# A change to a kernel

A Trainium2 kernel in raw Bass. Each change is traced through the code before it is run; then its result is given, and at the end why.

## The inputs

From the reference program:

~~~python
D_MODEL = 1024
BATCH = 1
SEQ = 1024
DEPTH = 1
GRID_W = 64
CTX_LEN = 256
EPS = 1e-6
ROPE_THETA = 10000.0
Q_BLOCK = 128
BRANCH_WIDTH = D_MODEL // 2
N_BRANCH = 3
DA_HEADS = 4
DA_V_DIM = BRANCH_WIDTH // DA_HEADS
DA_QK_DIM = DA_V_DIM // 2
POOL_WINDOWS = (2, 4, 8, 16)
POOL_GROUPS = 4
POOL_GROUP = BRANCH_WIDTH // POOL_GROUPS
WA_HEAD_DIM = 64
WA_HEADS = BRANCH_WIDTH // WA_HEAD_DIM
WA_KV_HEADS = 2
WA_GROUP = WA_HEADS // WA_KV_HEADS
WA_WINDOW = 128
WA_BLOCK = 128
D_FF = ((8 * D_MODEL + 3 * 256 - 1) // (3 * 256)) * 256
IN_SPLITS = (
    DA_HEADS * 2 * DA_QK_DIM,
    DA_HEADS * 2 * DA_QK_DIM,
    DA_HEADS * DA_V_DIM,
    BRANCH_WIDTH,
    WA_HEADS * WA_HEAD_DIM,
    WA_KV_HEADS * WA_HEAD_DIM,
    WA_KV_HEADS * WA_HEAD_DIM,
    N_BRANCH * D_MODEL,
)
kernel_name = 'hybrid_diffattn_pool_swa_adaln_block'
_drawn_inputs = setup_inputs
def setup_inputs(seed: int = 0) -> dict:
    key = jax.random.key(seed)
    ks = jax.random.split(key, 17)
    def nrm(k, shape, s):
        return jax.random.normal(k, shape, jnp.float32) * s
    return {
        'x': nrm(ks[0], (BATCH, SEQ, D_MODEL), 1.0),
        'c': nrm(ks[1], (BATCH, D_MODEL), 1.0),
        'ctx': nrm(ks[2], (BATCH, CTX_LEN, D_MODEL), 1.0),
        'c_ctx': nrm(ks[3], (D_MODEL,), 1.0),
        'w_ada': nrm(ks[4], (DEPTH, D_MODEL, 6 * D_MODEL), 0.5 * D_MODEL ** -0.5),
        'b_ada': nrm(ks[5], (DEPTH, 6 * D_MODEL), 0.02),
        'norm_g': 1.0 + nrm(ks[6], (DEPTH, 4, D_MODEL), 0.02),
        'w_in': nrm(ks[7], (DEPTH, D_MODEL, IN_WIDTH), D_MODEL ** -0.5),
        'da_lambda': nrm(ks[8], (DEPTH, 4, DA_QK_DIM), 0.1),
        'da_subln_g': 1.0 + nrm(ks[9], (DEPTH, DA_V_DIM), 0.02),
        'pool_w': nrm(ks[10], (DEPTH, POOL_GROUPS, POOL_GROUP, POOL_GROUP), POOL_GROUP ** -0.5),
        'pool_scale': 1.0 + nrm(ks[11], (DEPTH, BRANCH_WIDTH), 0.02),
        'wa_sink': nrm(ks[12], (DEPTH, WA_HEADS), 0.5),
        'w_branch': nrm(ks[13], (DEPTH, N_BRANCH, BRANCH_WIDTH, D_MODEL), BRANCH_WIDTH ** -0.5),
        'w_out': nrm(ks[14], (DEPTH, D_MODEL, D_MODEL), D_MODEL ** -0.5),
        'w_ffn_in': nrm(ks[15], (DEPTH, D_MODEL, 2 * D_FF), D_MODEL ** -0.5),
        'w_ffn_out': nrm(ks[16], (DEPTH, D_FF, D_MODEL), D_FF ** -0.5),
    }
def setup_inputs(seed=0):
    import zlib
    import numpy as np
    out = dict(_drawn_inputs(seed))
    spreads = {}
    factors = {'norm_g': 4.145, 'da_lambda': 5.024, 'da_subln_g': 8.0, 'pool_scale': 8.0, 'wa_sink': 8.0}
    for name, (base, spread) in spreads.items():
        noise = np.random.default_rng([zlib.crc32(name.encode()), seed]).standard_normal(out[name].shape)
        drawn = base * np.exp(spread * noise) if base else spread * noise
        out[name] = jnp.asarray(drawn.astype(out[name].dtype))
    for name, factor in factors.items():
        out[name] = (out[name] * factor).astype(out[name].dtype)
    return out
~~~

## The kernel

This version passes the check below. Parts that the changes do not touch are left out, as marked.

~~~python
import math
from contextlib import ExitStack
import numpy as np
import concourse.bass as bass
from concourse import mybir
F32 = mybir.dt.float32
F32R = mybir.dt.float32r
BF16 = mybir.dt.bfloat16
ALU = mybir.AluOpType
ACT = mybir.ActivationFunctionType
AX = mybir.AxisListType
P = 128
D = 1024
SEQ = 1024
CTX = 256
TOK = SEQ + CTX
KC = D // P
TL = SEQ // P
TT = TOK // P
HALF = 512
NH = SEQ // HALF
# ... lines 22 to 32 left out
POOL_WINDOWS = (2, 4, 8, 16)
D_FF = ((8 * D + 3 * 256 - 1) // (3 * 256)) * 256
FC = D_FF // P
# ... lines 36 to 45 left out
class Chain:
    def __init__(self, eng, sem, base=0):
        self.eng, self.sem, self.base, self.n = eng, sem, base, 0
# ... lines 49 to 51 left out
    def settle(self):
        self.eng.wait_ge(self.sem, self.base + self.n)
# ... lines 54 to 56 left out
def prepare(nc, sem, banks, io, keep):
    h_hi, h_lo, ident, neg_lam, sub_g = keep["h_hi"], keep["h_lo"], keep["ident"], keep["neg_lam"], keep["sub_g"]
    AW = 256
    ADA, BUFS = 2 * D // AW, 4
    UN = [(c, k) for c in range(3) for k in range(KC)]
    with ExitStack() as ctx:
        sb = lambda n, s, d=F32: ctx.enter_context(nc.sbuf_tensor(n, s, d))
        xt = sb("xt", [P, TT, D])
        ada = [sb(f"ada{j}", [P, KC, AW]) for j in range(BUFS)]
# ... lines 66 to 69 left out
        rows = keep["psum"][0:2, 4 * HALF:8 * HALF]
# ... lines 71 to 83 left out
        ada_in = [sem(f"pr_ada_in{j}") for j in range(BUFS)]
# ... lines 85 to 91 left out
        block = ctx.enter_context(nc.Block())
        @block.sync
        def _(sp):
            for dst, src in ((cond, io["cT"]), (ada_b, io["b_adaT"]), (norm_g, io["norm_gT"]), (ident, io["ident"]),
# ... lines 96 to 100 left out
            cv = io["ctx"].rearrange("(t p) d -> p t d", p=P)
            av = io["w_ada"].rearrange("(k p) n -> p k n", p=P)
            sp.dma_start(xt[:, 0:4, :], xv[:, 0:4, :]).then_inc(x_in[0], 16)
            for j in range(ADA):
                if j >= BUFS:
                    sp.wait_ge(ada_used, j - BUFS + 1)
                sp.dma_start(ada[j % BUFS][:], av[:, :, j * AW:(j + 1) * AW]).then_inc(ada_in[j % BUFS], 16)
# ... lines 108 to 113 left out
        def _(pe):
            pe.wait_ge(silu_ready, 1)
            for j in range(ADA):
                pe.wait_ge(ada_in[j % BUFS], 16 * (j // BUFS + 1))
                for k in range(KC):
                    mm = pe.matmul(rows[:, j * AW:(j + 1) * AW], silu[:, k, :], ada[j % BUFS][:, k, :], start=(k == 0),
# ... lines 120 to 122 left out
            for n in range(2 * KC):
                mm = pe.transpose(banks[4][:, 2 * n:2 * n + 2], row[:, n * P:(n + 1) * P], ident[0:2, 0:2])
            mm.then_inc(ada_turned, 1)
            for u, (c, k) in enumerate(UN):
# ... lines 127 to 129 left out
                for j, t in enumerate(CH[c]):
                    mm = pe.transpose(banks[u % 4][:, j * P:(j + 1) * P], xt[:, t, k * P:(k + 1) * P], ident[:])
# ... lines 132 to 156 left out
        def low_part(eng, u, c, k):
            w, t0 = len(CH[c]) * P, CH[c][0] * P
            eng.wait_ge(hi_ready, u + 1)
            eng.tensor_tensor(h_lo[:, k, t0:t0 + w], full[:, u % 4, 0:w], h_hi[:, k, t0:t0 + w].bitcast(F32),
# ... lines 161 to 167 left out
        def _(v):
# ... lines 169 to 174 left out
            ch.link(v.tensor_tensor(keep["silu_x"][:], cond[:, 0, :], econd[:, 0, :], ALU.mult))
# ... lines 176 to 209 left out
def project(nc, sem, banks, io, keep):
    h_hi, h_lo, ident = keep["h_hi"], keep["h_lo"], keep["ident"]
    with ExitStack() as ctx:
        sb = lambda n, s, d=F32: ctx.enter_context(nc.sbuf_tensor(n, s, d))
# ... lines 214 to 216 left out
        cosT, sinT = sb("cosT", [P, TL, HD]), sb("sinT", [P, TL, HD])
# ... lines 218 to 226 left out
        st_out, v_out = [sem(f"pj_st_out{j}") for j in range(2)], [sem(f"pj_v_out{j}") for j in range(2)]
        def content(kind, t):
            if kind == "q":
                return 0, 6, False
            return (0, 4, True) if t < TL else (P, 2, True)
        def tiles(kind):
            return TL if kind == "q" else TT
        LOOP_KINDS, LAST_KINDS = ("kv", "kv"), ("kv", "q")
        LAST = 2
        def item(it, j, t):
            return (it * 2 + j) * TT + t
        def uses(it, j, t):
            return (it * 2 + j) * (TT // 2) + t // 2
        CR = 2
        block = ctx.enter_context(nc.Block())
        @block.sync
        def _(sp):
            sp.dma_start(cosT[:], io["cosT"]).then_inc(table_in, 16)
            sp.dma_start(sinT[:], io["sinT"]).then_inc(table_in, 16)
            def turn(it, kinds, stacks, more):
                for j, kind in enumerate(kinds):
# ... lines 248 to 250 left out
                    for t in range(tiles(kind)):
                        col, units, has_v = content(kind, t)
                        skip = 4 - units if kind == "kv" else 0
                        if has_v:
                            sp.wait_ge(raw_ready, item(it, j, t) + 1 + 4)
                            sp.dma_start(io["vals"][it * 2 + j, t], raw[t % 2][:, 2 * P:GW]).then_inc(v_out[t % 2], 16)
                        sp.wait_ge(st_ready, item(it, j, t) + 1 + CR)
                        sp.dma_start(stacks(j)[skip:skip + units, :, t * P:(t + 1) * P].rearrange("u p n -> p u n"),
                                     st[t % 2][:, 0:units, :].bitcast(F32)).then_inc(st_out[t % 2], 16)
            with sp.Fori(0, LAST) as it:
                turn(it, LOOP_KINDS, lambda j: io["stacks_da"][it * 2 + j], True)
# ... lines 262 to 270 stand in the diff
                col, units, has_v = content(kind, t)
                bank = banks[(2 * j + t) % 4]
                pe.wait_ge(raw_ready, item(it, j, t) + 1)
                for k in range(KC):
                    if t == 0:
# ... lines 276 to 279 left out
            def turn_units(it, j, t, kind):
# ... lines 281 to 283 left out
                for u in range(units):
                    mm = pe.transpose(banks[4 + 2 * (t % 2) + u // 4][:, (u % 4) * P:(u % 4 + 1) * P],
                                      cut[t % 2][:, u, :, :].rearrange("p a d -> p (a d)").bitcast(F32), ident[:])
# ... lines 287 to 296 left out
            with pe.Fori(0, LAST) as it:
                turn(it, LOOP_KINDS)
            turn(LAST, LAST_KINDS)
        @block.scalar
        def _(act):
            def weight_hi(group, slot, k, landed):
                act.wait_ge(w_in[slot], landed)
                act.activation(w_hi[slot][:, k, :], w_raw[slot][:, k, :], ACT.Copy).then_inc(w_hi_ready, 1)
            def copy_units(it, j, t, kind):
                col, units, has_v = content(kind, t)
                act.wait_ge(turned, item(it, j, t) + 1 + CR)
                act.wait_ge(st_out[t % 2], 16 * uses(it, j, t) + 16)
# ... lines 309 to 315 left out
            def turn(it, kinds, more):
                todo = [(j, t, kind) for j, kind in enumerate(kinds) for t in range(tiles(kind))]
                for i, (j, t, kind) in enumerate(todo):
# ... lines 319 to 321 left out
                    act.wait_ge(v_out[t % 2], 16 * uses(it, j, t if kind == "kv" else 0) + 16)
# ... lines 323 to 331 left out
            for s in range(2):
                act.sem_inc(st_out[s], 16)
                act.sem_inc(v_out[s], 16)
            for k in range(KC):
                weight_hi(0, 0, k, 16)
            with act.Fori(0, LAST) as it:
                turn(it, LOOP_KINDS, True)
            turn(LAST, LAST_KINDS, False)
        def weight_lo(eng, group, slot):
            for k in range(KC):
                eng.wait_ge(w_hi_ready, group * KC + k + 1)
                eng.tensor_tensor(w_lo[slot][:, k, :], w_raw[slot][:, k, :], w_hi[slot][:, k, :].bitcast(F32),
                                  ALU.subtract).then_inc(w_lo_ready, 1)
        @block.gpsimd
        def _(pool):
            pool.wait_ge(w_lo_ready, KC)
            weight_lo(pool, 1, 1)
            with pool.Fori(1, LAST + 1) as it:
# ... lines 350 to 352 left out
        def _(v):
            def cut_tile(ch, it, j, t, kind):
# ... lines 355 to 359 left out
                if t < TL:
# ... lines 361 to 372 left out
            OWN = 2 * (5 * TL + (TT - TL))
# ... lines 374 to 382 left out
            with v.Fori(0, LAST) as it:
                assert turn(it, LOOP_KINDS) == OWN
            turn(LAST, LAST_KINDS)
# ... lines 386 to 393 left out
def features(nc, sem, banks, io, keep):
    h_hi, h_lo, psum = keep["h_hi"], keep["h_lo"], keep["psum"]
    silu_x, A2, B2, gate_row = keep["silu_x"], keep["A2"], keep["B2"], keep["gate_row"]
    G = len(POOL_WINDOWS)
    TILES = G + 3 * KC
    TURNS = 3 * KC // 2
    PAD = max(POOL_WINDOWS) // 2
# ... lines 401 to 403 left out
    with ExitStack() as ctx:
        sb = lambda n, s, d=F32: ctx.enter_context(nc.sbuf_tensor(n, s, d))
# ... lines 406 to 415 left out
        pw = sb("pw", [P, G, P])
        pw_hi, pw_lo = sb("pw_hi", [P, G, P], F32R), sb("pw_lo", [P, G, P], F32R)
        pscale = sb("pscale", [P, G])
        piece = [sb(f"piece{j}", [P, KC, AC]) for j in range(2)]
        brow, grow = (p[:].rearrange("p k n -> p (k n)") for p in piece)
        ones = sb("ones", [P, P])
# ... lines 422 to 426 left out
        gst_ready, gst_out = sem("ft_gst"), [sem(f"ft_gst_out{j}") for j in range(2)]
        upad_clear, u_ready, u_used, pooled, pool_done, yb_ready = (sem(f"ft_{n}") for n in
                                                        ("clear", "u", "u_used", "pooled", "pool_done", "yb"))
        yb_out, piece_used, ada_ready, dve = sem("ft_yb_out"), sem("ft_piece_used"), sem("ft_ada"), sem("ft_dve")
        pw_ready, rows_done, row_used = sem("ft_pw"), sem("ft_rows"), sem("ft_row_used")
        gates = io["gates"].rearrange("i m p n -> (i m) p n")
        block = ctx.enter_context(nc.Block())
        @block.sync
        def _(sp):
# ... lines 436 to 444 left out
            def store_gate(f):
                for n in range(NH):
                    sp.wait_ge(gst_ready, (f - G) * NH + n + 1)
                    sp.dma_start(gates[f - G][:, n * HALF:(n + 1) * HALF], gst[n][:]).then_inc(gst_out[n], 16)
            for g in range(G):
# ... lines 450 to 453 left out
                if g >= 1:
                    sp.wait_ge(yb_ready, g)
                    sp.dma_start(io["yb"][g - 1], yb[:]).then_inc(yb_out, 16)
            def turn(it, pieces, more):
                for j in range(2):
                    f = it * 2 + G + j
# ... lines 460 to 464 left out
            load_w(G + 2, 0)
            sp.wait_ge(yb_ready, G)
            sp.dma_start(io["yb"][G - 1], yb[:]).then_inc(yb_out, 16)
            store_gate(G)
            load_w(G + 3, 1)
            store_gate(G + 1)
            with sp.Fori(1, 1 + A_TURNS) as it:
# ... lines 472 to 477 stand in the diff
                if i:
                    sp.wait_ge(row_used, 2)
                sp.dma_start(brow, io["b_ada"][0:1, (2 + 3 * i) * D:(3 + 3 * i) * D].to_broadcast([P, D])).then_inc(row_in, 16)
                sp.dma_start(grow, io["norm_g"][1 + 2 * i:2 + 2 * i, :].to_broadcast([P, D])).then_inc(row_in, 16)
# ... lines 482 to 490 stand in the diff
                pe.wait_ge(w_lo_ready, f + 1)
                pe.wait_ge(taken, f + 1)
                for k in range(KC):
                    mm = wide_product(pe, [banks[2 * slot + n][:, :] for n in range(NH)],
                                      (w_hi[slot][:, k, :], w_lo[slot][:, k, :]),
                                      [(h_hi[:, k, n * HALF:(n + 1) * HALF], h_lo[:, k, n * HALF:(n + 1) * HALF])
                                       for n in range(NH)], k == 0, k == KC - 1)
                mm.then_inc(acc_done, 1)
            def pool_tile(g):
# ... lines 500 to 504 left out
                wide_product(pe, [banks[4 + n][:, :] for n in range(NH)], (pw_hi[:, g, :], pw_lo[:, g, :]),
                             [(pl_hi[:, n * HALF:(n + 1) * HALF], pl_lo[:, n * HALF:(n + 1) * HALF])
                              for n in range(NH)], True, True).then_inc(pool_done, 1)
            pe.sem_inc(acc_done, 2)
            for f in range(G):
# ... lines 510 to 512 left out
            tile(G, 0)
            pool_tile(G - 1)
            tile(G + 1, 1)
            with pe.Fori(1, TURNS - 1) as it:
                for j in range(2):
                    tile(it * 2 + G + j, j)
            def row_sums(i, first):
                for n in range(NH):
# ... lines 521 to 527 left out
            tile((TURNS - 1) * 2 + G, 0)
            pe.wait_ge(row_used, 1)
            row_sums(1, 4)
            tile((TURNS - 1) * 2 + G + 1, 1)
        @block.scalar
        def _(act):
            def weight_hi(f, slot, landed):
                act.wait_ge(w_in[slot], landed)
                act.wait_ge(acc_done, f + 1)
                act.activation(w_hi[slot][:], w_raw[slot][:], ACT.Copy).then_inc(w_hi_ready, 1)
            def gate(f, slot):
                act.wait_ge(acc_done, f + 3)
                for n in range(NH):
                    act.wait_ge(gst_out[n], 16 * (f - G) + 16)
                    ins = act.activation(gst[n][:], banks[2 * slot + n][:, :], ACT.Sigmoid)
                    ins.then_inc(gst_ready, 1)
                act.wait_ge(gst_ready, (f - G) * NH + NH)
                act.sem_inc(taken, 1)
            act.sem_inc(taken, 2)
            for n in range(NH):
                act.sem_inc(gst_out[n], 16)
# ... lines 549 to 553 left out
            for g in range(G):
# ... lines 555 to 557 left out
                act.activation(upad[:, PAD:PAD + SEQ], psum[:, 2 * HALF * (g % 2):2 * HALF * (g % 2 + 1)],
# ... lines 559 to 562 left out
            def turn(it, more):
                for j in range(2):
                    f = it * 2 + G + j
                    gate(f, j)
                    if more:
                        weight_hi(f + 2, j, 16 * (it + G // 2 + 2))
            with act.Fori(0, TURNS - 1) as it:
                turn(it, True)
            turn(TURNS - 1, False)
        def weight_lo(eng, f, slot):
            eng.wait_ge(w_hi_ready, f + 1)
            eng.tensor_tensor(w_lo[slot][:], w_raw[slot][:], w_hi[slot][:].bitcast(F32), ALU.subtract).then_inc(w_lo_ready, 1)
        @block.gpsimd
        def _(pool):
            pool.wait_ge(w_lo_ready, 2)
            with pool.Fori(1, TILES // 2) as it:
# ... lines 579 to 581 left out
        def _(v):
# ... lines 583 to 592 left out
            def branch(g):
                v.wait_ge(pool_done, g + 1)
                if g:
                    v.wait_ge(yb_out, 16 * g)
                v.tensor_scalar(yb[:], psum[:, 4 * HALF:6 * HALF], pscale[:, g:g + 1], None, ALU.mult).then_inc(yb_ready, 1)
            for g, w in enumerate(POOL_WINDOWS):
                v.wait_ge(u_ready, g + 1)
                src, width, step, i = upad, SEQ + 2 * PAD, 1, 0
                while step < w:
                    dst = win[i]
                    ch.link(v.tensor_tensor(dst[:, 0:width - step], src[:, 0:width - step], src[:, step:width], ALU.add))
                    src, width, step, i = dst, width - step, 2 * step, 1 - i
# ... lines 605 to 614 left out
            branch(G - 1)
            n0 = ch.n
            with v.Fori(0, A_TURNS) as it:
                own = Chain(v, dve, it * (4 * (KC - 1)) + n0)
                for q in range(4):
                    out = acc[:].rearrange("p (a n) -> p a n", n=AC)[:, it * 4 + q, :]
                    v.wait_ge(piece_in[q % 2], it * 32 + 16 * (q // 2) + 16)
                    own.link(v.tensor_scalar(out, piece[q % 2][:, 0, :], silu_x[:, 0:1], None, ALU.mult))
                    for k in range(1, KC):
                        ins = v.scalar_tensor_tensor(out=out, in0=piece[q % 2][:, k, :], scalar=silu_x[:, k:k + 1], in1=out,
# ... lines 625 to 637 left out
                                           op1=ALU.mult))
            for i in range(2):
                v.wait_ge(rows_done, i + 1)
                v.wait_ge(row_in, 32 * (i + 1))
# ... lines 642 to 647 stand in the diff
    for dst, s in ((q[:], src[0:2, :, 0:SEQ]), (k[:], src[2:4])):
        sp.dma_start(dst.bitcast(F32), s.rearrange("s p n -> p s n")).then_inc(landed, 16)
    for a, b in ((0, HD), (HD, 0)):
        sp.dma_start(ks[a:a + HD].bitcast(F32), src[2:4, b:b + HD].rearrange("s p n -> p s n")).then_inc(landed, 16)
    sp.dma_start(val[:], io["vals"][h].rearrange("t p n -> p t n")).then_inc(landed, 16)
# ... lines 653 to 655 left out
def load_window_qk(io, sp, kv, buffers, landed):
    qs, k_st, k_sw = buffers
    k = io["stacks_wa"][2 + kv]
    for dst, a, b in ((k_st, 0, 0), (k_st, HD, HD), (k_sw, 0, HD), (k_sw, HD, 0)):
        for d0, s0, w in ((0, SEQ, CTX), (CTX, 0, SEQ)):
            sp.dma_start(dst[a:a + HD, d0:d0 + w].bitcast(F32), k[b:b + HD, s0:s0 + w]).then_inc(landed, 16)
    for n in range(WA_GROUP):
        h = kv * WA_GROUP + n
        src = io["stacks_wa"][h - 6 if h >= 6 else h + 4]
        sp.dma_start(qs[n // 2][:, n % 2, 0:SEQ].bitcast(F32), src[:, 0:SEQ]).then_inc(landed, 16)
def diff(nc, sem, banks, io, keep):
    psum, ident, neg_lam, o, ss = keep["psum"], keep["ident"], keep["neg_lam"], keep["o"], keep["o_ss"]
    TILES = 2 * TL
    LAG_TURN, LAG_AV = 2, 3
    COLS = [(0, HALF), (HALF, HALF), (2 * HALF, TOK - 2 * HALF)]
    with ExitStack() as ctx:
        sb = lambda n, s, d=F32: ctx.enter_context(nc.sbuf_tensor(n, s, d))
# ... lines 673 to 692 left out
        def slot(it, i, what):
            n = 3 * (i - LAG_TURN) + RING.index(what)
            return n % 2, it * USES + n // 2
        block = ctx.enter_context(nc.Block())
# ... lines 697 to 702 stand in the diff
            sp.wait_ge(av_done, TL * 3)
            load_window_qk(io, sp, 0, window_buffers(keep), keep["qk_in"])
        @block.tensor
        def _(pe):
# ... lines 707 to 710 left out
            def scores(it, i):
                j, t = i // TL, i % TL
# ... lines 713 to 722 left out
            def turn(it, t, i, what):
                b, bank = use(it, i, what)
                for n, k in enumerate(KEYS[what]):
                    mm = pe.transpose(bank[:, n * P:(n + 1) * P], a[t % 2][:, k * P:(k + 1) * P], ident[:])
                return b, mm
            def products(t, bank):
                for k in range(TT):
                    mm = pe.matmul(bank[:, 2 * P:3 * P], at[t % 2][:, k, :], val[t // TL][:, k, :], start=(k == 0), stop=(k == TT - 1))
                return mm
            with pe.Fori(0, 2) as it:
# ... lines 733 to 758 left out
        def _(act):
            def exp(it, i, s):
# ... lines 761 to 764 left out
                act.activation(e[i % 2][s][:], psum[:, 3 * s * HALF:3 * s * HALF + TOK], ACT.Exp, scale=SCALE,
# ... lines 766 to 794 left out
            with act.Fori(0, 2) as it:
# ... lines 796 to 809 left out
        def _(v):
            def maximum(ch, it, i, s):
                v.wait_ge(sc_done[s], it * TILES + i + 1)
                ch.link(v.tensor_reduce(mx[:, s:s + 1], psum[:, 3 * s * HALF:3 * s * HALF + TOK], AX.X, ALU.max))
# ... lines 814 to 830 left out
            with v.Fori(0, 2) as it:
# ... lines 832 to 841 left out
def window(nc, sem, banks, io, keep):
    psum, ident, y_hi, y_lo = keep["psum"], keep["ident"], keep["y_hi"], keep["y_lo"]
    o_da, ss, sub_g = keep["o"], keep["o_ss"], keep["sub_g"]
    UN = 2 * TL
# ... lines 846 to 849 left out
    with ExitStack() as ctx:
        sb = lambda n, s, d=F32: ctx.enter_context(nc.sbuf_tensor(n, s, d))
# ... lines 852 to 861 left out
        on = [sb(f"on{j}", [P, 4, P]) for j in range(2)]
# ... lines 863 to 870 left out
        def tiles_of(u):
            blk = u // 2
            return [0, 1] + [2 + b for b in range(max(blk - 1, 0), min(blk + 2, TL))]
# ... lines 874 to 893 left out
        def ya_part(part, kv, g):
            return part[0][:, bass.ds(kv * 2 + g // NH, 1), g % NH * HALF:(g % NH + 1) * HALF].rearrange("p a q -> p (a q)")
        block = ctx.enter_context(nc.Block())
        @block.sync
        def _(sp):
            def load_v(kv):
                v = io["vals"][DA_HEADS].rearrange("t p (g d) -> g p t d", g=WA_KV)[kv]
                sp.dma_start(val[:, 2:TT, :], v[:, 0:TL, :]).then_inc(v_in, 16)
                sp.dma_start(val[:, 0:2, :], v[:, TL:TT, :]).then_inc(v_in, 16)
# ... lines 903 to 919 left out
        def _(pe):
# ... lines 921 to 941 left out
            def turn(kv, u):
                for s in range(2):
                    pe.wait_ge(exp_done[s], kv * UN + u + 2)
                for part, todo in enumerate(squares(u)):
                    b, bank = use(kv, "turn", u, part)
                    for n, (s, k) in enumerate(todo):
                        mm = pe.transpose(bank[:, n * P:(n + 1) * P], e[u % 2][s][:, k * P:(k + 1) * P], ident[:])
# ... lines 949 to 962 left out
            def out(kv, u):
                pe.wait_ge(o_ready, kv * UN + u + 1)
                b, bank = use(kv, "out", u)
                pe.transpose(bank[:, 0:P], o[u % 2][:].rearrange("p s d -> p (s d)"), ident[:]).then_inc(turned[b], 1)
            def turn_da(kv, g):
                pe.wait_ge(on_ready, kv * GROUPS + g + 1)
                b, bank = use(kv, "da", g)
                for n in range(4):
                    mm = pe.transpose(bank[:, n * P:(n + 1) * P], on[g % 2][:, n, :], ident[:])
                mm.then_inc(turned[b], 1)
            pe.wait_ge(const_ready, 2)
            with pe.Fori(0, WA_KV) as kv:
# ... lines 975 to 986 left out
        def _(act):
            def exp(kv, u, s):
# ... lines 989 to 995 left out
                act.activation(e[u % 2][s][:, 0:keys], psum[:, 2 * s * HALF + CTX:2 * s * HALF + CTX + keys], ACT.Exp, scale=SCALE,
# ... lines 997 to 1014 left out
            act.activation(ident_r[:], ident[:], ACT.Copy).then_inc(const_ready, 1)
# ... lines 1016 to 1021 left out
            with act.Fori(0, WA_KV) as kv:
# ... lines 1023 to 1035 left out
        def _(pool):
# ... lines 1037 to 1044 left out
            with pool.Fori(0, WA_KV) as kv:
# ... lines 1046 to 1052 left out
        def _(v):
            def maximum(ch, kv, u, s):
                keys = len(tiles_of(u)) * P
                v.wait_ge(sc_done[s], kv * UN + u + 1)
                ch.link(v.tensor_reduce(mx[:, s:s + 1], psum[:, 2 * s * HALF + CTX:2 * s * HALF + CTX + keys], AX.X, ALU.max))
# ... lines 1058 to 1106 left out
            with v.Fori(0, WA_KV) as kv:
# ... lines 1108 to 1133 left out
def merge(nc, sem, banks, io, keep):
    y_hi, y_lo, m = keep["y_hi"], keep["y_lo"], keep["m"]
    psum = keep["psum"]
    WN = 3 * BC * P
    with ExitStack() as ctx:
        sb = lambda n, s, d=F32: ctx.enter_context(nc.sbuf_tensor(n, s, d))
# ... lines 1140 to 1149 left out
        block = ctx.enter_context(nc.Block())
        @block.sync
        def _(sp):
            for j in range(2):
                sp.dma_start(g[j][:], gates[j]).then_inc(g_in[j], 16)
            with sp.Fori(0, TURNS - 1) as it:
# ... lines 1156 to 1163 left out
        def _(pe):
            def tile(t, j, phase):
                pe.wait_ge(w_lo_ready, t + 1)
                for i in range(3):
                    r = (3 * phase + i) % 4
                    pe.wait_ge(taken, t * 3 + i + 1)
                    for k in range(BC):
                        mm = wide_product(pe, [banks[2 * r + n] for n in range(NH)],
                                          (w_hi[j][:, i, k, :], w_lo[j][:, i, k, :]),
                                          [(y_hi[i][:, k, n * HALF:(n + 1) * HALF], y_lo[i][:, k, n * HALF:(n + 1) * HALF])
                                           for n in range(NH)], k == 0, k == BC - 1)
                    mm.then_inc(acc_done, 1)
            with pe.Fori(0, TURNS // 2) as it:
# ... lines 1177 to 1179 left out
        def _(act):
            with act.Fori(0, TURNS) as it:
# ... lines 1182 to 1185 left out
        def weight_lo(eng, t, j):
            eng.wait_ge(w_hi_ready, t + 1)
            eng.tensor_tensor(w_lo[j][:], w_raw[j][:], w_hi[j][:].bitcast(F32), ALU.subtract).then_inc(w_lo_ready, 1)
        @block.gpsimd
        def _(pool):
            pool.wait_ge(w_lo_ready, 2)
            with pool.Fori(1, TURNS) as it:
# ... lines 1193 to 1195 left out
        def _(v):
# ... lines 1197 to 1201 left out
            with v.Fori(0, TURNS // 2) as it:
                ch = Chain(v, dve, it * OWN)
                for q in range(4):
# ... lines 1205 to 1207 left out
                    for i in range(3):
                        r = (3 * q + i) % 4
                        v.wait_ge(acc_done, t * 3 + i + 8)
                        ins = v.tensor_tensor(out if i == 0 else tmp[:], psum[:, 2 * r * HALF:2 * (r + 1) * HALF],
# ... lines 1212 to 1220 left out
def residual(nc, sem, banks, io, keep):
    psum, ident, m, h_hi, h_lo = keep["psum"], keep["ident"], keep["m"], keep["h2_hi"], keep["h2_lo"]
    A2, B2, row = keep["A2"], keep["B2"], keep["gate_row"]
    RAW = 4
    with ExitStack() as ctx:
        sb = lambda n, s, d=F32: ctx.enter_context(nc.sbuf_tensor(n, s, d))
# ... lines 1227 to 1234 left out
        x_in, x_out = ([sem(f"rs_{n}{j}") for j in range(2)] for n in ("x_in", "x_out"))
# ... lines 1236 to 1238 left out
        block = ctx.enter_context(nc.Block())
        @block.sync
        def _(sp):
# ... lines 1242 to 1248 left out
            for t in range(TL):
                if t >= 2:
                    sp.wait_ge(x_out[t % 2], 16 * (t // 2))
                    sp.wait_ge(xn_ready, t - 1)
                sp.dma_start(x[t % 2][:], io["x"][t * P:(t + 1) * P, :]).then_inc(x_in[t % 2], 16)
                if t:
                    sp.wait_ge(x_ready, t)
# ... lines 1256 to 1263 stand in the diff
                pe.wait_ge(xn_ready, t + 1)
                if t >= 2:
                    pe.wait_ge(full_ready, KC * (t - 1))
                for k in range(KC):
                    mm = pe.transpose(banks[4 + 2 * (t % 2) + k // 4][:, (k % 4) * P:(k % 4 + 1) * P], xn[:, k * P:(k + 1) * P],
                                      ident[:])
                mm.then_inc(turned, 1)
            for t in range(TL):
# ... lines 1272 to 1274 left out
                for k in range(KC):
                    if t == 0:
                        pe.wait_ge(w_lo_ready, k + 1)
                    for n in range(NH):
# ... lines 1279 to 1284 left out
            turn(TL - 1)
        @block.scalar
        def _(act):
# ... lines 1288 to 1296 left out
            for t in range(TL):
                acc = psum[:, 2 * (t % 2) * HALF:2 * (t % 2 + 1) * HALF]
# ... lines 1299 to 1309 left out
                if t + 2 < TL:
# ... lines 1311 to 1318 left out
        def _(pool):
# ... lines 1320 to 1324 left out
            for t in range(1, TL):
                cut_m(t)
        @block.vector
        def _(v):
# ... lines 1329 to 1334 left out
            for t in range(TL):
                acc = psum[:, 2 * (t % 2) * HALF:2 * (t % 2 + 1) * HALF]
# ... lines 1337 to 1357 left out
def ffn_in(nc, sem, banks, io, keep):
    psum, h_hi, h_lo, f = keep["psum"], keep["h2_hi"], keep["h2_lo"], keep["f"]
    DEPTH = 4
    TURNS = 2 * FC // DEPTH
    with ExitStack() as ctx:
        sb = lambda n, s, d=F32: ctx.enter_context(nc.sbuf_tensor(n, s, d))
# ... lines 1364 to 1366 left out
        act_g = [sb(f"i_act{j}", [P, HALF]) for j in range(2)]
        w_in = keep["i_in"]
        w_hi_ready, w_lo_ready, acc_done, silu_ready, f_ready = (sem(f"fi_{n}") for n in ("w_hi", "w_lo", "acc", "silu", "f"))
        w_ff = io["w_ff"]
# ... lines 1371 to 1376 stand in the diff
                    sp.dma_start(w_raw[j], w_ff[m, j]).then_inc(w_in[j], 16)
            for j in range(2):
                sp.wait_ge(w_lo_ready, 2 * FC - 1 + j)
                sp.dma_start(keep["stage"][j][:], io["w_ffn_out"][j * P:(j + 1) * P, :]).then_inc(keep["u_in"][j], 16)
        @block.tensor
        def _(pe):
            with pe.Fori(0, TURNS) as it:
                for b in range(DEPTH):
# ... lines 1385 to 1387 left out
                    for k in range(KC):
                        mm = wide_product(pe, [banks[2 * b + n] for n in range(NH)],
                                          (w_hi[b % 2][:, k, :], w_lo[b % 2][:, k, :]),
                                          [(h_hi[:, k, n * HALF:(n + 1) * HALF], h_lo[:, k, n * HALF:(n + 1) * HALF])
                                           for n in range(NH)], k == 0, k == KC - 1)
                    mm.then_inc(acc_done, 1)
        @block.scalar
        def _(act):
            def weight_hi(b, slot, landed):
                act.wait_ge(w_in[slot], landed)
                act.wait_ge(acc_done, b + 1)
                act.activation(w_hi[slot][:], w_raw[slot], ACT.Copy).then_inc(w_hi_ready, 1)
            def silu(it, b):
                act.wait_ge(acc_done, it * DEPTH + b + 3)
                for n in range(NH):
# ... lines 1403 to 1412 left out
            with act.Fori(0, TURNS - 1) as it:
                turn(it, True)
            turn(TURNS - 1, False)
        def weight_lo(eng, b, slot):
            eng.wait_ge(w_hi_ready, b + 1)
            eng.tensor_tensor(w_lo[slot][:], w_raw[slot], w_hi[slot][:].bitcast(F32), ALU.subtract).then_inc(w_lo_ready, 1)
        @block.gpsimd
        def _(pool):
            pool.wait_ge(w_lo_ready, 2)
            with pool.Fori(1, FC) as m:
# ... lines 1423 to 1425 left out
        def _(v):
# ... lines 1427 to 1430 left out
            with v.Fori(0, TURNS) as it:
                for b in range(1, DEPTH, 2):
                    v.wait_ge(acc_done, it * DEPTH + b + 3)
                    for n in range(NH):
                        v.wait_ge(silu_ready, it * DEPTH + b + n)
                        v.tensor_tensor(f[:, it * 2 + b // 2, n * HALF:(n + 1) * HALF], banks[2 * b + n], act_g[n][:],
                                        ALU.mult).then_inc(f_ready, 1)
def ffn_out(nc, sem, banks, io, keep):
    psum, f, w_raw, w_in = keep["psum"], keep["f"], keep["stage"], keep["u_in"]
# ... lines 1440 to 1447 stand in the diff
        f_hi, f_lo = ([sb(f"uf_{n}{j}", [P, HALF], F32R) for j in range(BUFS)] for n in ("hi", "lo"))
        y = [sb(f"u_y{t}", [P, D]) for t in range(T)]
        x = [sb(f"u_x{t}", [P, D]) for t in range(T)]
        row = sb("late_row", [P, D])
# ... lines 1452 to 1454 left out
        w_hi_ready, w_lo_ready, f_hi_ready, f_lo_ready, acc_k, acc_done = (
            sem(f"fo_{n}") for n in ("w_hi", "w_lo", "f_hi", "f_lo", "acc_k", "acc"))
        ss_ready, mean_ready, root_ready, y_ready, out_ready, stored, dve = (
            sem(f"fo_{n}") for n in ("ss", "mean", "root", "y", "out", "stored", "dve"))
# ... lines 1459 to 1472 stand in the diff
            return k + c * FC, (q + c * FC) % BUFS
        @block.sync
        def _(sp):
            sp.dma_start(row[:], io["late_row"].to_broadcast([P, D])).then_inc(row_in, 16)
# ... lines 1477 to 1480 left out
            def load_w(c, k, q):
                j = (q + c * FC) % 2
                sp.wait_ge(w_lo_ready, k + (c * FC + 1))
                sp.dma_start(w_raw[j][:], w_out[k + 2 if q < FC - 2 else k + 2 - FC]).then_inc(w_in[j], 16)
            def store(c):
                for t in range(T):
                    sp.wait_ge(out_ready, c * T + t + 1)
                    sp.dma_start(io["out"][(c * T + t) * P:(c * T + t + 1) * P, :], y[t][:]).then_inc(stored, 16)
                    if c + 1 < NH:
# ... lines 1490 to 1493 left out
            with sp.Fori(0, (FC - 2) // 2) as it:
                for q in range(2):
                    load_w(0, it * 2 + q, q)
            for k in range(FC - 2, FC):
# ... lines 1498 to 1501 left out
            with sp.Fori(2, (FC - 2) // 2) as it:
# ... lines 1503 to 1505 left out
            sp.wait_ge(stored, 16 * NH * T)
        @block.tensor
        def _(pe):
            def tile(c, q, t, j):
                for n in range(NH):
                    mm = parts_product(pe, banks[2 * t + n],
                                       (f_hi[j][:, t * P:(t + 1) * P], f_lo[j][:, t * P:(t + 1) * P]),
                                       (w_hi[j][:, n * HALF:(n + 1) * HALF], w_lo[j][:, n * HALF:(n + 1) * HALF]),
                                       q == 0, q == FC - 1)
                return mm
            def step(c, k, q):
                s, j = place(c, k, q)
                if q == FC - 1:
                    return
                pe.wait_ge(w_lo_ready, s + 1)
                pe.wait_ge(f_lo_ready, s + 1)
                if q == FC - 2:
                    pe.wait_ge(w_lo_ready, s + 2)
                    pe.wait_ge(f_lo_ready, s + 2)
                    for t in range(T):
                        tile(c, q, t, j)
                        tile(c, q + 1, t, (j + 1) % BUFS).then_inc(acc_done, 1)
                    pe.wait_ge(acc_done, (c + 1) * T)
                    pe.sem_inc(acc_k, 2)
                    return
                for t in range(T):
                    if c and q == 0:
                        pe.wait_ge(y_ready, (c - 1) * T + t + 1)
                    mm = tile(c, q, t, j)
                mm.then_inc(acc_k, 1)
            halves(pe, step, lambda c: None)
        @block.scalar
        def _(act):
            def cut(c, k, q):
                s, j = place(c, k, q)
                S = q + c * FC
# ... lines 1542 to 1545 left out
            def norms(c):
                for t in range(T):
# ... lines 1548 to 1551 left out
                    act.activation(junk[:], psum[:, 2 * t * HALF:2 * (t + 1) * HALF], ACT.Square,
# ... lines 1553 to 1555 left out
            act.sem_inc(acc_k, BUFS)
# ... lines 1557 to 1572 left out
        def _(v):
            def cut(c, k, q):
                s, j = place(c, k, q)
                v.wait_ge(w_hi_ready, s + 1)
                v.tensor_tensor(w_lo[j][:], w_raw[(q + c * FC) % 2][:], w_hi[j][:].bitcast(F32), ALU.subtract)\
                 .then_inc(w_lo_ready, 1)
            ch = Chain(v, dve)
            def scale(c):
                v.wait_ge(row_in, 16)
                for t in range(T):
# ... lines 1583 to 1590 left out
                    v.scalar_tensor_tensor(out=y[t][:], in0=psum[:, 2 * t * HALF:2 * (t + 1) * HALF], scalar=one, in1=row[:],
                                           op0=ALU.mult, op1=ALU.mult).then_inc(y_ready, 1)
            halves(v, cut, scale)
def tables():
# ... lines 1595 to 1604 left out
    turn = lambda a: np.ascontiguousarray(a.reshape(TL, P, HD).transpose(1, 0, 2))
# ... lines 1606 to 1611 left out
    return {"cosT": turn(cos2), "sinT": turn(sin2), "ident": np.eye(P, dtype=f), "mask": mask.reshape(P, 3 * P),
            "inv_count": inv_count.astype(f)}
def lay_out(x, c, ctx, c_ctx, w_ada, b_ada, norm_g, w_in, da_lambda, da_subln_g, pool_w, pool_scale, wa_sink,
# ... lines 1615 to 1626 left out
    w_ff = a(np.asarray(w_ffn_in)[0].reshape(KC, P, 2, FC, P).transpose(3, 2, 1, 0, 4))
    cT = a(np.stack([np.asarray(c)[0], np.asarray(c_ctx)]).reshape(2, KC, P).transpose(2, 0, 1))
    return {
        "x": a(np.asarray(x)[0]), "ctx": a(np.asarray(ctx)[0]), "cT": cT,
# ... lines 1631 to 1637 left out
SCRATCH = {"stacks_da": [DA_HEADS, 4, P, TOK], "stacks_wa": [10, P, TOK], "vals": [DA_HEADS + 1, TT, P, P],
           "gates": [3, KC, P, SEQ], "yb": [BC, P, SEQ], "x_mid": [TL, P, D], "late_row": [1, D]}
def program(nc, io, upto=99):
    with ExitStack() as ctx:
        lasting = lambda name: ctx.enter_context(nc.semaphore(name))
        taken = []
        def sem(name):
            taken.append(nc.alloc_semaphore(name=name))
            return taken[-1]
# ... lines 1647 to 1653 stand in the diff
        with ExitStack() as first:
            keep["h_hi"] = tensor(first, "h_hi", [P, KC, TOK], F32R)
            keep["h_lo"] = tensor(first, "h_lo", [P, KC, TOK], F32R)
            with ExitStack() as pj:
# ... lines 1658 to 1664 left out
            attention = ctx.enter_context(ExitStack())
# ... lines 1666 to 1673 left out
        keep["o"] = tensor(attention, "o", [P, DA_HEADS * TL, P], F32, "right")
        keep["o_ss"] = tensor(attention, "o_squares", [P, DA_HEADS * TL], F32, "right")
# ... lines 1676 to 1680 left out
        keep["stage"] = [tensor(ctx, f"stage{j}", [P, D]) for j in range(2)]
        for n in ("b_in", "o_in", "i_in", "u_in"):
            keep[n] = [sem(f"{n}{j}") for j in range(2)]
        with ExitStack() as ys, ExitStack() as ms:
# ... lines 1685 to 1693 left out
            with ExitStack() as h2:
# ... lines 1695 to 1699 left out
                keep["f"] = tensor(ctx, "f", [P, FC, SEQ], F32, "right")
# ... lines 1701 to 1718 left out
~~~

## The check

Each version is built for the chip and then run in the instruction-level simulator with its race detector on. The run must end, and the outputs must be finite and agree with the reference within bounds. A version can fail by a data race, a semaphore race, a deadlock, NaN or inf, wrong values, a read of memory that it has not written, or a refusal by the build. The simulator fills memory that was never written with NaN and refuses most reads of bytes that still belong to an earlier tile.

## Change 1, to the kernel above

~~~diff
--- before.py
+++ after.py
@@ -262,9 +262,8 @@
             for j in range(2):
                 sp.dma_start(keep["f_raw"][j][:], io["w_feat"][j]).then_inc(keep["f_in"][j], 16)
             turn(LAST, LAST_KINDS, lambda j: io["stacks_wa"][4 * j:4 * j + 4 + 2 * j], False)
-            for s in range(2):
-                sp.wait_ge(st_out[s], 16 * (uses(LAST, 1, TL) + 1))
-                sp.wait_ge(v_out[s], 16 * (uses(LAST, 1, 0) + 1))
+            keep["stores"] += [(st_out[s], 16 * (uses(LAST, 1, TL) + 1)) for s in range(2)]
+            keep["stores"] += [(v_out[s], 16 * (uses(LAST, 1, 0) + 1)) for s in range(2)]
         @block.tensor
         def _(pe):
             def accumulate(it, j, t, kind):
@@ -472,6 +471,7 @@
                 turn(it, 1, True)
             with sp.Fori(1 + A_TURNS, TURNS - 1) as it:
                 turn(it, 0, True)
+            wait_for_stores(sp, keep)
             load_head(io, sp, 0, keep["head0"], keep["head0_in"])
             sp.wait_ge(ada_ready, 1)
             for i in range(2):
@@ -482,9 +482,7 @@
             turn(TURNS - 1, 0, False)
             sp.wait_ge(row_used, 3)
             sp.dma_start(io["late_row"], upad[0:1, 0:D]).then_inc(yb_out, 16)
-            for n in range(NH):
-                sp.wait_ge(gst_out[n], 16 * (3 * KC + 1))
-            sp.wait_ge(yb_out, 16 * (G + 1))
+            keep["stores"] += [(gst_out[n], 16 * (3 * KC + 1)) for n in range(NH)] + [(yb_out, 16 * (G + 1))]
         @block.tensor
         def _(pe):
             def tile(f, slot):
@@ -642,6 +640,10 @@
                 out = (gate_row[:], upad[:, 0:D])[i]
                 fin.link(v.tensor_tensor(out, psum[:, (6 - 2 * i) * HALF:(8 - 2 * i) * HALF], brow, ALU.add))
                 v.tensor_tensor(out, out, grow, ALU.mult).then_inc(row_used, 1)
+def wait_for_stores(sp, keep):
+    for landed, count in keep["stores"]:
+        sp.wait_ge(landed, count)
+    keep["stores"] = []
 def load_head(io, sp, h, buffers, landed):
     q, k, ks, val = buffers
     src = io["stacks_da"][h]
@@ -697,6 +699,7 @@
         @block.sync
         def _(sp):
             load_head(io, sp, 1, heads[1], head_in[1])
+            wait_for_stores(sp, keep)
             for j in range(2):
                 sp.wait_ge(av_done, TL * (j + 1))
                 load_head(io, sp, 2 + j, heads[j], head_in[j])
@@ -1256,8 +1259,7 @@
                     sp.dma_start(io["x_mid"][t - 1], x[(t - 1) % 2][:]).then_inc(x_out[(t - 1) % 2], 16)
             sp.wait_ge(x_ready, TL)
             sp.dma_start(io["x_mid"][TL - 1], x[(TL - 1) % 2][:]).then_inc(x_out[(TL - 1) % 2], 16)
-            for j in range(2):
-                sp.wait_ge(x_out[j], 16 * TL // 2)
+            keep["stores"] += [(x_out[j], 16 * TL // 2) for j in range(2)]
         @block.tensor
         def _(pe):
             def turn(t):
@@ -1371,6 +1373,7 @@
         block = ctx.enter_context(nc.Block())
         @block.sync
         def _(sp):
+            wait_for_stores(sp, keep)
             with sp.Fori(1, FC) as m:
                 for j in range(2):
                     sp.wait_ge(w_lo_ready, m * 2 + j - 1)
@@ -1440,8 +1443,8 @@
     T = 4
     BUFS = 4
     STEPS = NH * FC
-    HEAD = (2, 3)
-    LOOP = (FC - 4 - HEAD[0]) // BUFS, (FC - 4 - HEAD[1]) // BUFS
+    HEAD = 2
+    LOOP = (FC - 4 - HEAD) // BUFS
     with ExitStack() as ctx:
         sb = lambda n, s, d=F32: ctx.enter_context(nc.sbuf_tensor(n, s, d))
         w_hi, w_lo = ([sb(f"u_{n}{j}", [P, D], F32R) for j in range(BUFS)] for n in ("hi", "lo"))
@@ -1459,14 +1462,14 @@
         block = ctx.enter_context(nc.Block())
         def halves(eng, step, between):
             for c in range(NH):
-                for k in range(HEAD[c]):
+                for k in range(HEAD):
                     step(c, k, k)
                 if c:
                     between(c - 1)
-                with eng.Fori(0, LOOP[c]) as it:
+                with eng.Fori(0, LOOP) as it:
                     for q in range(BUFS):
-                        step(c, it * BUFS + (HEAD[c] + q), HEAD[c] + q)
-                for k in range(HEAD[c] + LOOP[c] * BUFS, FC):
+                        step(c, it * BUFS + (HEAD + q), HEAD + q)
+                for k in range(HEAD + LOOP * BUFS, FC):
                     step(c, k, k)
             between(NH - 1)
         def place(c, k, q):
@@ -1647,7 +1650,7 @@
         tensor = lambda stack, n, s, d=F32, side="left": stack.enter_context(nc.sbuf_tensor(n, s, d, side=side))
         psum = ctx.enter_context(nc.psum_tensor("psum", [P, 8 * HALF], F32))
         banks = [psum[:, i * HALF:(i + 1) * HALF] for i in range(8)]
-        keep = {"psum": psum, "silu_x": tensor(ctx, "silu_x", [P, KC]), "ident": tensor(ctx, "ident", [P, P]),
+        keep = {"stores": [], "psum": psum, "silu_x": tensor(ctx, "silu_x", [P, KC]), "ident": tensor(ctx, "ident", [P, P]),
                 "neg_lam": tensor(ctx, "neg_lam", [P, 1]), "sub_g": tensor(ctx, "sub_g_sb", [P, 1]),
                 "gate_row": tensor(ctx, "gate_row", [P, D]),
                 "A2": tensor(ctx, "A2", [P, KC]), "B2": tensor(ctx, "B2", [P, KC])}
~~~

### Trace

1. Hunks in order.
   - `project`, sync: the final waits on `st_out[s]` and `v_out[s]` become entries of `keep["stores"]`.
   - `features`, sync: `wait_for_stores(sp, keep)` before `load_head(io, sp, 0, ...)`. The final waits on `gst_out[n]` and `yb_out` become entries.
   - New helper `wait_for_stores`: waits on each entry, then empties the list.
   - `diff`, sync: the helper runs after `load_head(io, sp, 1, ...)`.
   - `residual`, sync: the final `x_out[j]` waits become entries.
   - `ffn_in`, sync: the helper runs first.
   - `ffn_out`: `HEAD` goes from (2, 3) to 2, `LOOP` becomes a scalar, and `halves` follows.
   - `program`: `keep` starts with `"stores": []`.

2. List handling. `project` appends four entries (two st_out, two v_out). `features` waits on them and rebinds the list to empty, then appends two gst_out and one yb_out. `diff` drains those three. `residual` appends two and `ffn_in` drains them. Nothing is appended after that. The key exists before the phases run. The tuples hold a semaphore and a Python integer, because LAST = 2 is a constant. Each phase's sync body appends after its own drain, so no entry is dropped.

3. Counts.
   - st_out: `uses(2, 1, 8)` = 5·5 + 4 = 29, so the threshold is 480. Two `kv,kv` turns give 4·5 = 20 stores per slot, the last kv gives 5 and q gives 4, which makes 29. With the initial `act.sem_inc(st_out[s], 16)` that is 480.
   - v_out: `uses(2, 1, 0)` = 25, threshold 416. Five kv passes of 5 stores plus the initial credit give 26·16 = 416.
   - gst_out: 24 stores and one credit, 16·25 = 400.
   - yb_out: four yb stores and `late_row`, 80.
   - x_out: four each, 64.
   
   Each threshold is the final total, so a full wait proves that every store landed. Later waits on SP cannot be met by other increments.

4. Can an added wait hang? In `features` SP waits only for DMAs it issued itself in `project`. In `diff` and `ffn_in` the same holds. DMA completion does not depend on a later engine step. The semaphores come from `sem(name)`, which appends to `taken`. Whether any are cleared or released between phases is in lines 1658 to 1718, left out. A release between `project` and `features`, or between `features` and `diff`, would break the waits, but no printed line shows one. The printed evidence is that `keep["b_in"]` and its kin also come from `sem` and are used across phases.

5. DRAM readers.
   - `stacks_da` and `vals`: first read by `load_head(io, sp, 0, ...)`, directly below the new wait on the same sequencer. `load_head(..., 1, ...)` in `diff` comes later on SP.
   - `stacks_wa`: read by `load_window_qk` at the end of `diff`'s SP body.
   - `gates` and `yb`: `merge` reads gates. yb is consumed after diff as far as printed, and diff's SP body waits for both first.
   - `late_row`: read in `ffn_out`, and landed since `diff`.
   - `x_mid`: reread only in `ffn_out`, while `ffn_in` waits first.
   
   The Trainium skill's DMA page says that the completion semaphore, not the queue, orders a dependent DMA; each reader sits behind such a wait.

6. SBUF sources of the stores in flight. Do later phases overwrite `st`, `raw`, `gst`, `yb`, `upad` or `x` before they were read? All are stack tensors freed at phase end, and an exit barrier of engines would not prove the DMA reads finished. Addresses decide.
   - project to features: `st` and `raw` lie among project's tensors. Six weight buffers of [P, 8, 384] F32 would take 72 KiB, but their declarations are left out. `features` starts at the same base with tensors mostly of a few KiB each. Its list is partly left out as well, so the overlap cannot be formed. `head0`, about 33 KiB (q 8, k 10, ks 10, val 5), is written only after the new wait.
   - features to diff: features' tensors sit above `h_hi` and `h_lo`, 40960 bytes each, 81920 together. Those two are released before `diff` allocates. `heads[1]` (33 KiB), `e` (four times 5 KiB), `a` and `at` (10 KiB each) come to about 73 KiB, which could fit inside the released range; the remaining declarations are unprinted.
   - residual to ffn_in: `f` is 22·4096 = 90112 bytes on the right side. ffn_in's preloaded tiles 0 and 1 write `f[:, 0]`. Tiles from 2 on need `w_ff[m, j]`, loaded by SP after `wait_for_stores`, so `f[:, 1:]` is ordered behind the x_mid stores. ffn_in's own `w_hi` and `w_lo` are written at once on the left. Residual's x lies behind unprinted declarations.
   
   This point stays open: no printed line places an in-flight source under an early write.

7. `ffn_out` trips, FC = 22. Before: half 0 ran 0..1, loop 4·4 covering 2..17, tail 18..21. Half 1 ran 0..2, loop 15//4 = 3 turns covering 3..14, tail 15..21. After: both halves run 0..1, 2..17, 18..21. All 22 steps are covered once. `q == 0`, `FC - 2` and `FC - 1` stay in static parts. In the loop k = 4·it + 2 + q and the passed q is 2 + q, congruent mod 4, so `place` gives the same slot: half 1, k = 2, 6 and 14 all map to (2 + 22) % 4 = 0. The w_raw slot (q + 22) % 2 matches too.

8. Does running `between(0)` after step 1 of half 1 hang? Cuts s = 22 and 23 use slots 2 and 3, last used by steps 18 and 19. With `act.sem_inc(acc_k, BUFS)` each needs those steps only. PE ends half 0 at q = 20, raises acc_done to 4, then adds 2 to acc_k. Norms and `scale(0)` need acc_done; PE step 0 of half 1 waits y_ready, t + 1 per bank pair, and w_lo_ready 23, already given. Cut k = 2 (s = 24) follows norms on ACT and scale on DVE and needs acc_k from step 20, already given.

9. SP side. `load_w(1, 0, 0)` waits w_lo_ready 23 and `load_w(1, 1, 1)` waits 24, both before scale. `load_w(1, 2, ·)` waits 25, which now follows `scale(0)`. scale(0) waits row_in and the norms, and first use of y needs no store, so SP waiting at 25 would still be released. If the store comes first, it needs out_ready, which follows y_ready. No cycle appears either way. The exact interleaving is in lines 1498 to 1501, left out.

10. PSUM in half 1: `if c and q == 0: pe.wait_ge(y_ready, (c - 1) * T + t + 1)` keeps the readout of banks 2t and 2t + 1 ahead of the overwriting matmul. This is unchanged, and step 0 is still in the static head. `ch` in `scale` counts only Python links; its count is unaffected by where the head ends.

11. Weighing. The counts, list order, DRAM readers and loop split close. The riskiest access is an early write of a following phase over a store source still being read, possible in `features` over `st`. For `x_mid` and the head 0 destination it is closed by the placement of `wait_for_stores(sp, keep)` ahead of the SP loads. If it fails, a data race is the likeliest form. The printed lines show no fault, so the forecast is a pass with that reservation.

Verdict before the run: it passes the check (chance of passing: 66 in 100).

### Result

The version failed with a data race.

~~~text
RaceCondition: Single-core race (core 0)
WRITE(ones) without proper synchronization with prior op READ(st0) that updates pj_st_out0 to 480, but this WRITE only waited on pj_st_out0 >= 464. The prior op is SDMA packets on HWDGE queue of SP (qSPDynamicHW) engines 0,1,2,3,4,5,6,7,8,9,10,11,12,13,14,15 (#133 on engine 0).
Prior Instruction I-947 :  SP DMACopy wait:S[pj_st]>=59 out=[dt.float32@stacks_wa_dram_set+656128:[[1280, 128], [163840, 6], [1, 128]]] in=[dt.float32@st0_set:[[768, 128], [128, 6], [1, 128]]] queue=qSPDynamicHW mode=Copy oob_is_err=True cce_op=AluOpType.bypass single_packet=False ant_dge_precooked=True  update:S[pj_st_out0]+=16
Current Instruction I-4419 : DVE Memset out=[dt.float32@ones_set:[[128, 128], [1, 128]]] mode=Const constant=1065353216  update:S[ft_dve]++1
  Fil
~~~

## Trying a fix

The message pairs a DVE Memset of `ones` in `features` with the SP store I-947 that reads `st0` and raises pj_st_out0 to 480; the Memset knew only 464. I-947 waits pj_st>=59, which is `item(2, 1, 6) + 1 + CR`, the last q store of slot 0. Inside `project`, `copy_units` waits at most 16·28 + 16 = 464 per slot, so only the removed final wait proved 480. The deferred entry holds back SP late in `features`, not DVE. Slot 1's last store, t = 7, has the same gap. A repair can let both stores land before `project`'s tensors are reused by any engine, with the wait on SP before the block ends. `v_out` may stay deferred: ACT already waits 416 on both slots in the q turn.

~~~diff
--- before.py
+++ after.py
@@ -263,5 +263,6 @@
                 sp.dma_start(keep["f_raw"][j][:], io["w_feat"][j]).then_inc(keep["f_in"][j], 16)
             turn(LAST, LAST_KINDS, lambda j: io["stacks_wa"][4 * j:4 * j + 4 + 2 * j], False)
-            keep["stores"] += [(st_out[s], 16 * (uses(LAST, 1, TL) + 1)) for s in range(2)]
+            for s in range(2):
+                sp.wait_ge(st_out[s], 16 * (uses(LAST, 1, TL) + 1))
             keep["stores"] += [(v_out[s], 16 * (uses(LAST, 1, 0) + 1)) for s in range(2)]
         @block.tensor
~~~

SP again waits for 480 on both `st_out` slots before `project` ends, so every engine enters `features` behind those reads. The counts are those of the passing kernel, so no wait can hang. The remaining risk is a second fault hidden by the first: `gst`, `yb` or `upad` under an early write in `diff`, or residual's `x` under one in `ffn_in`. Those layouts rest on left-out declarations, so the chance stays moderate. Chance of passing: 66 in 100.

The patched version passed the check.

The run confirms that waiting for both `st_out` slots inside `project` cures this race, though the patched version was not run on a chip. It gives up the overlap of the last q stores with the start of `features`. The `v_out`, `gst_out`, `yb_out` and `x_out` waits stay deferred in a passing run, each untested alone. A wait on DVE before the memset of `ones` might also serve, but other early writers may stand in left-out lines.

## Why change 1 failed

A compute instruction may take over a buffer's bytes only once it is ordered behind the completion of the DMA that reads them, as by a wait for its full completion increment on a path that also orders the new writer. The rule comes from the message, and the Trainium skill's DMA page agrees: only the full semaphore increment shows that a transfer has finished. Before the change, SP's closing waits stood ahead of the end of `project`. A chip is exposed too, since the memset could change bytes the DMA has yet to read. How often it would is not run.

The trace in hindsight. Step 6 reached the right question, asking whether a later phase overwrites `st` before it is read. It left the point open, and step 11 turned "The printed lines show no fault" into a pass. Safety was taken from the lack of a printed address.

The printed code showed enough to weigh it the other way. `project` and `features` each open their own `ExitStack` of `nc.sbuf_tensor`, so freed bytes can be handed on. The deferred wait for the full count stands on SP after two loops of `features`. Step 3 had the total, but no step compared it with the last wait of the other engines.

Step 5 tested readers of DRAM only, and step 11 names `x_mid` and the head 0 destination as closed. For `x_mid` it claims too much: step 6 itself notes that `ffn_in` writes `w_hi` and `w_lo` at once, and a wait on SP does not hold those writes off the source tensors `x` of `residual`. Step 5 also places the use of `yb` without a printed reader.

The loop split of step 7 recounts correctly, and the patched version passed with it. The deferred `gst_out`, `yb_out` and `x_out` waits follow the same pattern as `st_out`. They stay deferred in the patched version, and its run reported no race over their sources. What keeps those sources apart from early writes rests on left-out lines.

To carry over. When a wait for outgoing DMAs moves past the end of a phase whose SBUF is freed, check every engine's writes that are not ordered behind the wait's new place against the store's full count, not only the readers of its DRAM destination. An overlap that cannot be ruled out counts as a fault risk.
